# A change to a kernel

A Trainium2 kernel in raw Bass. Each change is traced through the code before it is run; then its result is given, and at the end why.

## The inputs

From the reference program:

~~~python
D_MODEL = 1024
BATCH = 1
SEQ = 256
DEPTH = 1
DEC_BATCH = 8
DEC_SEQ = 16
PAST_LEN = 128
CHUNK = 64
D_MIX = D_MODEL
D_RET = D_MIX // 2
D_CONV = D_MIX - D_RET
N_RET_HEADS = 4
HEAD_DIM = D_RET // N_RET_HEADS
CONV_W = 3
N_EXPERTS = 32
TOP_K = 4
D_FF = D_MODEL
SWIGLU_LIMIT = 7.0
SWIGLU_ALPHA = 1.702
ROPE_BASE = 10000.0
LN_EPS = 1e-5
GN_EPS = 1e-5
MOE_BLOCK = 128
DEEPNORM_ALPHA = (2.0 * DEPTH) ** 0.25
DEEPNORM_BETA = (8.0 * DEPTH) ** -0.25
D_IN_PROJ = 4 * D_RET + 3 * D_CONV
kernel_name = "hybrid_retention_shortconv_moe_step"
_drawn_inputs = setup_inputs
def setup_inputs(seed: int = 0) -> dict:
    key = jax.random.key(seed)
    ks = jax.random.split(key, 24)
    f32 = jnp.float32
    nrm = lambda k, shape, scale: jax.random.normal(k, shape, f32) * scale
    return {
        "x_prompt": nrm(ks[0], (BATCH, SEQ, D_MODEL), 1.0),
        "x_sample": nrm(ks[1], (DEC_BATCH, DEC_SEQ, D_MODEL), 1.0),
        "state_retention": nrm(ks[2], (DEPTH, DEC_BATCH, N_RET_HEADS, HEAD_DIM, HEAD_DIM), 0.3),
        "state_conv": nrm(ks[3], (DEPTH, DEC_BATCH, CONV_W - 1, D_CONV), 1.0),
        "w_in": nrm(ks[4], (DEPTH, D_MODEL, D_IN_PROJ), D_MODEL ** -0.5),
        "beta_ret": 1.0 + nrm(ks[5], (DEPTH, D_RET), 0.02),
        "beta_conv": 1.0 + nrm(ks[6], (DEPTH, D_CONV), 0.02),
        "conv_w": nrm(ks[7], (DEPTH, CONV_W, D_CONV), CONV_W ** -0.5),
        "conv_b": nrm(ks[8], (DEPTH, D_CONV), 0.02),
        "w_out": nrm(ks[9], (DEPTH, D_MIX, D_MODEL), D_MIX ** -0.5 * DEEPNORM_BETA),
        "ln1_g": 1.0 + nrm(ks[10], (DEPTH, D_MODEL), 0.02),
        "ln1_b": nrm(ks[11], (DEPTH, D_MODEL), 0.02),
        "w_router": nrm(ks[12], (DEPTH, D_MODEL, N_EXPERTS), D_MODEL ** -0.5),
        "b_router": nrm(ks[13], (DEPTH, N_EXPERTS), 0.01),
        "w_gu": nrm(ks[14], (DEPTH, N_EXPERTS, D_MODEL, 2 * D_FF), D_MODEL ** -0.5),
        "b_gu": nrm(ks[15], (DEPTH, N_EXPERTS, 2 * D_FF), 0.01),
        "w_down": nrm(ks[16], (DEPTH, N_EXPERTS, D_FF, D_MODEL), D_FF ** -0.5 * DEEPNORM_BETA),
        "b_down": nrm(ks[17], (DEPTH, N_EXPERTS, D_MODEL), 0.01),
        "ln2_g": 1.0 + nrm(ks[18], (DEPTH, D_MODEL), 0.02),
        "ln2_b": nrm(ks[19], (DEPTH, D_MODEL), 0.02),
    }
def setup_inputs(seed=0):
    import zlib
    import numpy as np
    out = dict(_drawn_inputs(seed))
    spreads = {}
    factors = {'beta_ret': 4.618,
     'beta_conv': 3.648,
     'conv_b': 3.727,
     'b_router': 3.477,
     'b_gu': 8.0,
     'b_down': 8.0,
     'ln2_g': 2.895,
     'ln2_b': 2.841}
    for name, (base, spread) in spreads.items():
        noise = np.random.default_rng([zlib.crc32(name.encode()), seed]).standard_normal(out[name].shape)
        drawn = base * np.exp(spread * noise) if base else spread * noise
        out[name] = __import__('jax').numpy.asarray(drawn.astype(out[name].dtype))
    for name, factor in factors.items():
        out[name] = (out[name] * factor).astype(out[name].dtype)
    return out
~~~

## The kernel

This version passes the check below. Parts that the changes do not touch are left out, as marked.

~~~python
import math
from contextlib import ExitStack
import numpy as np
import concourse.bass as bass
from concourse import mybir
F32 = mybir.dt.float32
BF16 = mybir.dt.bfloat16
F32R = mybir.dt.float32r
I32 = mybir.dt.int32
U32 = mybir.dt.uint32
ALU = mybir.AluOpType
ACT = mybir.ActivationFunctionType
AXX = mybir.AxisListType.X
D = 1024
KC = D // 128
SEQ, STREAMS, STEP = 256, 8, 16
PAST = 128
T = SEQ + STREAMS * STEP
NT = T // 128
PT = SEQ // 128
DR = 512
H, HD = 4, 128
# ... lines 23 to 25 left out
E = 32
TOPK = 4
FF = 1024
LIMIT = 7.0
FAR = 4096.0
# ... lines 31 to 33 left out
SLOTS = 64
# ... lines 35 to 37 left out
NB = E + OV
# ... lines 39 to 53 left out
SIDE = EARLY + LATE
FIRST_FILLS = PAIR_PIECES - len(SIDE)
# ... lines 56 to 61 stand in the diff
    [0, 128, 1 + SLOTS, 128, 8, 96, 1, 32, OV, MORE]).tolist()
C_W = C_HALF + OV // 4
M_COS, M_SIN, M_QD, M_KD = np.cumsum([0, NT * 64, NT * 64, H * STEP]).tolist()
M_W = M_KD + NT * H
def constants():
# ... lines 67 to 79 left out
    lg = np.log(gamma)
# ... lines 81 to 100 left out
def build(nc, x_tok, x_t, s_ret, conv_in, w_in, w_out, chan, beta_ret, ln1, ln2, w_router, b_router,
# ... lines 102 to 104 left out
    with es:
        def sb(name, shape, dt=F32, ctx=es):
            return ctx.enter_context(nc.sbuf_tensor(name, shape, dt))
        def sem(name):
            return es.enter_context(nc.semaphore(name))
# ... lines 110 to 121 left out
        cst = sb("cst", [128, C_W])
        biasp = sb("biasp", [3 * E, 3 * D], BF16)
        sel_all = sb("sel_all", [3 * E, NB])
        rank_all = sb("rank_all", [128, NT, NB])
# ... lines 126 to 131 left out
        rstd = sb("rstd", [128, NT])
# ... lines 133 to 135 left out
        ident = cst[:, C_ID:C_ID + 128]
        banks = es.enter_context(nc.psum_tensor("bank", [128, 8, 512], F32))
        bank = [banks[:, i, :] for i in range(8)]
        mix = ExitStack()
        with ExitStack() as early:
            x_hi = sb("x_hi", [128, KC, T], F32R, early)
        xt = sb("xt", [128, KC, T], ctx=mix)
# ... lines 143 to 156 left out
        chn = sb("chn", [128, CT, 5], ctx=mix)
        btr = sb("btr", [128, H], ctx=mix)
        cin = sb("cin", [128, CT, STREAMS, 2], ctx=mix)
        ust = sb("ust", [128, CT, 2 + 2 * STREAMS], ctx=mix)
        gst = sb("gst", [128, NT, H, 6], ctx=mix)
        gmv = sb("gmv", [128, NT, H, 2], ctx=mix)
        gve = sb("gve", [128, NT, H], ctx=mix)
        grs = sb("grs", [128, NT, H], ctx=mix)
# ... lines 165 to 173 stand in the diff
        def carve(words):
            cut[0] += words
# ... lines 176 to 187 stand in the diff
        x_landed = hflat.rearrange("p (k t) -> p k t", k=KC)
        scores = hflat[:, 0:H * 512].rearrange("p (h n) -> p h n", h=H)
# ... lines 190 to 192 left out
        late_out, late_sum = hflat[:, 2048:2560], hflat[:, 2560:3072]
        late_small = rank_all[:, :, :].rearrange("p t n -> p (t n)")
        small = [0]
        def late(*shape):
            words = math.prod(shape)
            small[0] += words
            assert small[0] <= NT * NB
# ... lines 200 to 206 stand in the diff
        mixed_hi = x_hi
        mix.close()
        with ExitStack() as early:
            early_rooms = sb("early_rooms", [128, len(EARLY), PW], ctx=early)
# ... lines 211 to 219 left out
        onehot = sb("onehot", [128, NT, 128])
# ... lines 221 to 248 left out
        dve_step = sem("dve_step")
# ... lines 250 to 268 left out
        half_gathered, first_xg, first_xg_v = map(sem, ("half_gathered", "first_xg", "first_xg_v"))
        h_t, h_t_out = sem("h_t"), sem("h_t_out")
        mixed_hi_ready, mixed_lo_ready, mix_low_mm = sem("mixed_hi_ready"), sem("mixed_lo_ready"), sem("mix_low_mm")
        out_hi_ready, out_lo_ready = sem("out_hi_ready"), [sem(f"out_lo_ready{n}") for n in range(2)]
        logit_mm, lg_out, nm_ready, exp_ready, mask_ready = map(
            sem, ("logit_mm", "lg_out", "nm_ready", "exp_ready", "mask_ready"))
        rank_mm, r_t, r_t_out = map(sem, ("rank_mm", "r_t", "r_t_out"))
        first_slots, gates_out = sem("first_slots"), sem("gates_out")
# ... lines 277 to 283 left out
        act_tr, act_t_ready, out_ready = map(sem, ("act_tr", "act_t_ready", "out_ready"))
        oo_hi_ready, oo_lo_ready = sem("oo_hi_ready"), sem("oo_lo_ready")
# ... lines 286 to 294 stand in the diff
        comb_banks = (2, 3, 4, 2, 3, 4)
        def mixer_room(i):
# ... lines 297 to 299 left out
        def out_words(n, c):
            return mixer_room(IN_PIECES + 2 * n + c // 4), slice((c % 4) * 512, (c % 4 + 1) * 512)
# ... lines 302 to 346 left out
        def _(sp):
# ... lines 348 to 368 left out
            def load_mixer_tables():
                sp.dma_start(cst[:, :], consts).then_inc(cst_in, 16)
# ... lines 371 to 445 left out
            def pair_pieces(first, ea, eb, odd, early=False):
                for j, units in runs:
# ... lines 448 to 450 left out
                    else:
                        sp.wait_ge(piece_used, first + (j + units - WIDE))
# ... lines 453 to 491 left out
            first_room(HIGH_ROOMS[1][1])
# ... lines 493 to 499 stand in the diff
                sp.wait_ge(piece_used, MIX_PIECES + piece_of[g - WIDE] + 1)
# ... lines 501 to 503 left out
            for a in range(2):
                pair = ASIDE_PAIRS + 1 + a
                pair_pieces(MIX_PIECES + PAIR_PIECES * pair, 2 * pair, 2 * pair + 1, odd=a == 1, early=True)
# ... lines 507 to 523 left out
        def _(pe):
# ... lines 525 to 672 left out
            def wout(t, chunks):
# ... lines 674 to 686 left out
                elif c == KC - 1:
                    mm.then_inc(mix_mm, 1)
            def transpose_h(t, n):
                pe.wait_ge(h_raw, NT * n + t + 1)
                for c in range(4 * n, 4 * n + 4):
# ... lines 692 to 723 stand in the diff
                    mm = pe.matmul(bank[6 + c // 4][:, (c % 4) * 128:(c % 4 + 1) * 128],
                                   hid[:, t, c * 128:(c + 1) * 128], onehot[:, t, :],
# ... lines 726 to 731 stand in the diff
                        pe.matmul(bank[2 * a + n][64 * hf:64 * hf + 64, :], sel[:, a, :],
                                  biasp[:, n * FF + hf * 512:n * FF + (hf + 1) * 512], start=True, stop=False)
# ... lines 734 to 745 left out
            logits(0, 0)
            wout(NT - 1, (5,))
# ... lines 748 to 772 stand in the diff
            def count_before():
                pe.wait_ge(more_ready, 1)
                pe.matmul(bank[4][0:3 * E, 1:2], cst[0:E, C_TRIR:C_TRIR + 96], ovt[0:E, 0:1], start=True, stop=True)
                pe.matmul(bank[4][0:1, 2:3], ovt[0:E, 0:1], ones[0:E, 0:1], start=True, stop=True)\
# ... lines 777 to 821 left out
            def run_landed(j, units, turn, odd):
# ... lines 823 to 828 left out
                pe.wait_ge(slot_full[g % WIDE], 16 * per_turn * turn + 16 * once)
# ... lines 830 to 840 left out
            def gate_up(a, turn, odd, between):
                for c in range(KC):
                    if c in between:
                        between[c]()
                    if turn is None:
                        w = landed(GU_PIECES * a + c)
                    elif c % GU_RUN == 0:
                        w_run = run_landed(GU_PIECES * a + c, GU_UNITS, turn, odd).rearrange("p (k n) -> p k n", n=2 * FF)
                    if turn is not None:
                        w = w_run[:, c % GU_RUN, :]
                    for n in range(2):
                        for hf in range(2):
                            col = n * FF + hf * 512
                            mm = pe.matmul(bank[2 * a + n][64 * hf:64 * hf + 64, :],
                                           xg[:, c, 64 * a:64 * a + 64], w[:, col:col + 512],
                                           start=False, stop=(c == KC - 1))
                    mm.then_inc(piece_used, 1)
            def down(a, turn, odd, between):
# ... lines 859 to 862 left out
                for c in range(KC):
# ... lines 864 to 870 left out
                    if c % run == 0:
                        if type(turn) is tuple and j in LATE:
                            w = side_landed(turn[0], j)
                        else:
                            if odd and j == PAIR_PIECES - DN_UNITS:
                                pe.wait_ge(last_low_full, 16 * turn + 16)
# ... lines 877 to 888 left out
            def last_down(turn):
# ... lines 890 to 894 left out
                for c in range(KC):
# ... lines 896 to 900 left out
                    elif c == DN_RUN:
                        pe.wait_ge(last_low_full, 16 * turn + 16)
# ... lines 903 to 913 left out
                    for k, q in order:
# ... lines 915 to 919 left out
                        if (k, q) == (KC - 1, 0):
                            mm.then_inc(late_pe, 1)
                    if c % 2 == 1:
# ... lines 923 to 937 stand in the diff
                if e == 0:
                    pe.wait_ge(late_act, act_values)
                for t in range(NT):
                    for hf in range(2):
                        mm = pe.matmul(bank[6 + e][64 * hf:64 * hf + 64, :], onehot[:, t, 64 * e:64 * e + 64],
                                       xy[:, t, hf * 512:(hf + 1) * 512], start=(t == 0), stop=(t == NT - 1))
                mm.then_inc(late_pe, 1)
            def last_norm_rows(n, p):
# ... lines 946 to 949 left out
                else:
                    pe.wait_ge(late_act, act_gain)
# ... lines 952 to 972 stand in the diff
            def combine(p, parts, then_gates=None):
                pe.wait_ge(oo_lo_ready, 2 * p + 2)
# ... lines 975 to 988 left out
            def pair(turn, odd=False, tables=False, last=False):
                first = turn is None
                p = 0 if first else turn[0] if type(turn) is tuple else 2 * turn + ASIDE_PAIRS + (2 if odd else 1)
                if last:
                    pe.wait_ge(late_act, act_offset)
                if not first:
                    pe.wait_ge(sel_ready, p + 1)
# ... lines 996 to 1003 stand in the diff
                    pe.wait_ge(onehot_ready, 1)
                    gates()
                    count()
                if not first:
                    pe.wait_ge(y_added, 6 * p)
                gate_up_bias(1)
                gate_up(1, turn, odd, {4: lambda: transpose_act(0, p, 2 if first else DN_RUN)}
                        | ({1: lambda: late_rows(0), 2: lambda: late_rows(1)} if last else {})
# ... lines 1012 to 1021 left out
                if last:
                    last_down(turn)
                else:
                    down(1, turn, odd, {})
                if first:
                    pe.wait_ge(tab_ready, 1)
# ... lines 1028 to 1035 stand in the diff
            less = (ASIDE_PAIRS + 3) // 2
            twos = pe.value_load(ntab[0:1, 1:2], min_val=E // 4 - less, max_val=NB // 4 - less)
            with pe.Fori(0, twos) as turn:
                pair(turn, odd=False)
                pair(turn, odd=True)
            pair(twos, odd=False, tables=True)
            pair(twos, odd=True, last=True)
        @block.scalar
        def _(act):
# ... lines 1045 to 1047 left out
            def high_parts(*halves):
                for n in halves:
# ... lines 1050 to 1059 left out
                    act.copy(w_parts[:, n % PARTS, 0, :], w).then_inc(w_hi_ready, 1)
            for k in range(KC):
# ... lines 1062 to 1065 left out
                act.copy(x_hi[:, k, :], x_landed[:, k, :]).then_inc(x_hi_ready, 1)
# ... lines 1067 to 1073 left out
            for t in range(NT):
                tok_done(act, 3, t)
                act.copy(vv[:, t, :], bank[3 + t][:, :]).then_inc(v_out, 1)
# ... lines 1077 to 1084 left out
            for c in range(CT):
                chan_done(act, 4, c)
                act.copy(z[:, c, 0:T], bank[chan_banks[c]][:, 0:T]).then_inc(c_out, 1)
            def out_high_parts(n, chunks):
                for c in chunks:
# ... lines 1090 to 1092 left out
                    act.copy(out_hi(n, c), room(r)[:, o]).then_inc(out_hi_ready, 1)
# ... lines 1094 to 1104 left out
            act.copy(kk[:, 0, :], bank[3][:, :]).then_inc(stp_out, 1)
# ... lines 1106 to 1124 left out
            for h, b in enumerate((0, 3, 2, 1)):
# ... lines 1126 to 1129 left out
                act.copy(mixed_hi[:, h, :], qkt[:, h, :]).then_inc(mixed_hi_ready, 1)
            act.wait_ge(piece_used, IN_PIECES)
            act.dma_start(xy[:, :, :], x_tok.rearrange("(t p) n -> p t n", p=128)).then_inc(x_in, 16)
            for c in range(CT):
                act.wait_ge(conv_ready, c + 1)
                act.copy(mixed_hi[:, H + c, :], qkt[:, H + c, :]).then_inc(mixed_hi_ready, 1)
            out_high_parts(1, range(KC))
            act.wait_ge(piece_used, IN_PIECES + 2)
            for n in range(2):
# ... lines 1139 to 1145 stand in the diff
                act.wait_ge(row_shift, t + 1)
                for n in range(2):
# ... lines 1148 to 1159 stand in the diff
            act.wait_ge(router_in, 64)
            act.wait_ge(half_gathered, 1)
            for c in range(4):
                act.activation(xg[:, c, :], bank[6][:, c * 128:(c + 1) * 128], ACT.Identity, scale=ln1_t[:, 0, c:c + 1],
                               bias=ln1_t[:, 1, c:c + 1]).then_inc(first_xg, 1)
            def copy_gates(n):
                act.wait_ge(gt_mm, n)
                act.copy(gt[:, :], bank[5][:, 0:T])
                for a in range(2):
                    r = slice(64 * a, 64 * a + 64)
                    act.copy(gate_s[r, :], bank[5][r, T + a:T + a + 1]).then_inc(gt_ready, 1)
# ... lines 1171 to 1177 left out
            def copy_act_t(p, a):
                act.wait_ge(act_tr, 2 * p + a + 1)
                act.copy(act_t[:, a, :, :].rearrange("p k n -> p (k n)"), bank[5][:, :]).then_inc(act_t_ready, 1)
            def norm_tables(n):
                for hf in range(2):
                    act.wait_ge(late_pe, (pe_gain, pe_offset)[n][hf])
                    ins = act.copy(lnp[:, n, hf * 512:(hf + 1) * 512], bank[hf][:, :])
                ins.then_inc(late_act, 1)
            def pair(p, first=False, tables=False):
# ... lines 1187 to 1189 left out
                for a in range(2):
# ... lines 1191 to 1196 left out
                    if first and a == 0:
                        act.wait_ge(r_t, 1)
                        act.copy(tr[:, 0, :], bank[6][0:E, 0:T]).then_inc(r_t_out, 1)
                        act.copy(tr[:, 1, :], bank[7][0:E, 0:T]).then_inc(r_t_out, 1)
                for a in range(2):
                    act.wait_ge(piece_used, PAIR_PIECES * p + MIX_PIECES + 2 * GU_PIECES + DN_PIECES * (a + 1))
                    for hf in range(2):
                        act.copy(oo_raw[64 * a:64 * a + 64, hf, :],
# ... lines 1205 to 1207 left out
                    if a == (1 if first else 0):
                        for i in range(2):
                            act.wait_ge(gathered if i else gathered_low, p + 1)
                            act.copy(xg[:, 4 * i:4 * i + 4, :].rearrange("p k n -> p (k n)"), bank[6 + i][:, :])\
# ... lines 1212 to 1220 stand in the diff
                    act.wait_ge(late_pe, pe_rows[e])
                    act.copy(late_x[e], bank[6 + e][:, :]).then_inc(late_act, 1)
                copy_act_t(p, 0)
                act.wait_ge(late_act, act_offset)
                for hf in range(2):
                    r = slice(64 * hf, 64 * hf + 64)
                    ins = act.copy(late_gb[r, :, :], lnp[r, :, hf * 512:(hf + 1) * 512])
                ins.then_inc(late_act, 1)
                activations(p, 1)
                copy_act_t(p, 1)
                act.wait_ge(late_act, act_values)
                act.wait_ge(piece_used, PAIR_PIECES * p + MIX_PIECES + 2 * GU_PIECES + DN_PIECES)
                act.activation(late_out, bank[down_banks[0]][:, :], ACT.Copy, scale=late_val[:, 0, 2:3])\
                    .then_inc(late_act, 1)
# ... lines 1235 to 1242 left out
        def _(pool):
# ... lines 1244 to 1288 left out
            pool.wait_ge(late_dve, dve_index)
            pool.wait_ge(rows_stored, 16 * (NT + 1))
            for e, done in enumerate((late_sum, up_c[:, :])):
                pool.wait_ge(late_dve, dve_rows[e])
# ... lines 1293 to 1295 left out
        def _(dve):
            chain = [0]
            def link(ins):
                chain[0] += 1
                ins.then_inc(dve_step, 1)
                dve.wait_ge(dve_step, chain[0])
# ... lines 1302 to 1307 left out
            for n, (dst, b) in enumerate(((qo, 0), (qo, 1), (qo, 2), (kk, 3), (kk, 4), (kk, 5))):
# ... lines 1309 to 1319 left out
                for s in range(2):
                    ins = dve.tensor_tensor(ps[:, :, s, :], src[:, :, 1 - s, :], sin.to_broadcast([128, H, 64]), ALU.mult)
                link(ins)
                dve.tensor_tensor(out[:, :, 0, :], pc[:, :, 0, :], ps[:, :, 0, :], ALU.subtract)
                ins = dve.tensor_tensor(out[:, :, 1, :], pc[:, :, 1, :], ps[:, :, 1, :], ALU.add)
                ins.then_inc(rotated, 1)
# ... lines 1326 to 1331 left out
            for n in (1, 2):
                for m in range(n, 3):
                    r = slice(E * m, E * (m + 1))
                    ins = dve.tensor_tensor(bias32[r, :], bias32[r, :], biasp[r, :], ALU.subtract)
                    link(ins)
                    ins = dve.tensor_copy(biasp[r, :], bias32[r, :])
                    if n < m:
                        link(ins)
            ins.then_inc(bias_split, 1)
# ... lines 1341 to 1362 left out
            for t in range(NT):
                ins = dve.tensor_tensor(kk[:, t, :].rearrange("p (h d) -> p h d", h=H),
# ... lines 1365 to 1367 left out
            ins.then_inc(kd_ready, 1)
# ... lines 1369 to 1375 left out
            for t in range(NT):
                for h in range(H):
                    ins = dve.bn_stats(gst[:, t, h, :], bank[t][:, h * 128:(h + 1) * 128])
                link(ins)
                for h in range(H):
                    ins = dve.bn_aggr(gmv[:, t, h, :], gst[:, t, h, :])
                link(ins)
                dve.tensor_scalar_add(gve[:, t, :], gmv[:, t, :, 1], EPS).then_inc(gn_var, 1)
            for t in range(NT):
                dve.wait_ge(gn_rstd, t + 1)
                for h in range(H):
                    ins = dve.tensor_scalar(qo[:, t, h * 128:(h + 1) * 128], bank[t][:, h * 128:(h + 1) * 128],
                                            gmv[:, t, h, 0:1], grs[:, t, h:h + 1], ALU.subtract, ALU.mult)
                ins.then_inc(o_free, 1)
# ... lines 1390 to 1416 left out
            for tap in (1, 2):
                if tap > 1:
                    link(ins)
                for c in range(CT):
                    ins = dve.scalar_tensor_tensor(z[:, c, :], u[:, c, tap:tap + ZW], chn[:, c, tap:tap + 1],
# ... lines 1422 to 1443 left out
            def residual(t, n):
# ... lines 1445 to 1452 left out
                ins = dve.bn_stats(stat[:, t, n, :], hid[:, t, o])
                if n == 1:
                    link(ins)
            def logit_offset(t):
                dve.wait_ge(ln_rstd, t + 1)
                dve.scalar_tensor_tensor(shift[:, t:t + 1], mv[:, t, 0:1], -1.0, rstd[:, t:t + 1], ALU.mult, ALU.mult)\
                    .then_inc(row_shift, 1)
                dve.wait_ge(row_shift, t + 1)
                link(dve.scalar_tensor_tensor(lg[:, t, :], wr_sum[:, 0, :], shift[:, t:t + 1], wr_sum[:, 1, :],
                                              ALU.mult, ALU.add))
            def router_sums():
                dve.wait_ge(wr_ready, 2)
                dve.reduce_sum(wr_sum[:, :, :].rearrange("p r e -> p (r e)"),
                               wr_parts.rearrange("p k r e -> p (r e) k"), AXX).then_inc(wr_sum_in, 1)
# ... lines 1467 to 1471 left out
            def gain_and_offset():
                dve.wait_ge(ln1_in, 32)
                for t in range(NT):
                    ins = dve.tensor_tensor(hid[:, t, :], hid[:, t, :], lnp[:, 0, :], ALU.mult)
# ... lines 1476 to 1494 stand in the diff
                link(dve.tensor_tensor(ex[:, t, :], ex[:, t, :], msk[:, t, :], ALU.mult))
                link(dve.reduce_sum(gs[:, t, 0:1], ex[:, t, :], AXX))
                link(dve.reciprocal(gs[:, t, 1:2], gs[:, t, 0:1]))
                dve.tensor_scalar(gate_all[:, t, 0:E], ex[:, t, :], gs[:, t, 1:2], None, ALU.mult)\
                    .then_inc(gates_out, 1)
            def first_pair_slots(t0, t1):
                dve.wait_ge(rank_mm, t1)
                n = t1 - t0
                link(dve.scalar_tensor_tensor(rank_all[:, t0:t1, 0:E], bank[3][:, t0 * E:t1 * E]
                                              .rearrange("p (t e) -> p t e", t=n), 1.0, msk[:, t0:t1, :],
                                              ALU.add, ALU.mult))
                dve.tensor_tensor(onehot[:, t0:t1, :].rearrange("p t (a s) -> p t a s", a=2),
                                  cst[:, C_IOTA + 1:C_IOTA + 1 + SLOTS].unsqueeze(1).unsqueeze(1)
                                  .to_broadcast([128, n, 2, SLOTS]),
                                  rank_all[:, t0:t1, 0:2].unsqueeze(3).to_broadcast([128, n, 2, SLOTS]),
                                  ALU.is_equal).then_inc(first_slots, 1)
            def rows_of(n):
                dve.tensor_copy(sel[:, :, :], sel_all[:, bass.ds(2 * n, 2)].unsqueeze(2)
                                .to_broadcast([3 * E, 2, SLOTS])).then_inc(sel_ready, 1)
            def down_rows_of(n):
                dve.tensor_copy(sel_down[:, :, :], sel_all[:, bass.ds(2 * n, 2)].unsqueeze(2)
                                .to_broadcast([3 * E, 2, SLOTS])).then_inc(sel_down_ready, 1)
            out_low_parts(0, range(4, KC))
            mixed_low(*range(KC))
            out_low_parts(1, range(KC))
# ... lines 1520 to 1525 stand in the diff
            link(dve.tensor_copy(sel_all[:, 0:E], cst[0:3 * E, C_SEL:C_SEL + E]))
# ... lines 1527 to 1530 left out
            logit_offset(0)
            residual(1, 1)
            row_stats(1, 2)
            logit_offset(1)
# ... lines 1535 to 1544 stand in the diff
            for c in range(4, KC):
                dve.tensor_scalar(xg[:, c, :], bank[7][:, (c - 4) * 128:(c - 3) * 128], ln1_t[:, 0, c:c + 1],
                                  ln1_t[:, 1, c:c + 1], ALU.mult, ALU.add).then_inc(first_xg_v, 1)
# ... lines 1548 to 1551 left out
            link(dve.tensor_tensor(msk3[:, 0:E], msk[:, 0, :], msk[:, 1, :], ALU.add))
# ... lines 1553 to 1558 left out
            def more_blocks():
# ... lines 1560 to 1562 left out
                dve.reduce_sum(more, thr_w, AXX).then_inc(more_ready, 1)
# ... lines 1564 to 1613 left out
            def late_tables(p):
# ... lines 1615 to 1617 left out
                for t in range(NT):
                    ins = dve.tensor_scalar(late_tab[:, t, 1:2], cst[:, C_EC:C_EC + 1], 2.0, 256.0 * t - FAR,
# ... lines 1620 to 1624 left out
                dve.sem_inc(late_dve, 1)
            def row_norm(t):
                for n in range(2):
                    ins = dve.bn_stats(stat[:, t, n, :], xy[:, t, n * 512:(n + 1) * 512])
                link(ins)
                row_stats(t, NT + t + 1)
            def norm_early(t):
                dve.wait_ge(late_act, act_gain)
# ... lines 1633 to 1637 left out
                dve.wait_ge(late_act, act_offset)
                for n in range(2):
                    o = slice(n * 512, (n + 1) * 512)
                    dve.wait_ge(y_centred, 2 * t + n + 1)
                    dve.scalar_tensor_tensor(xy[:, t, o], xy[:, t, o], rstd[:, t:t + 1], lnp[:, 1, o],
                                             ALU.mult, ALU.add).then_inc(y_done, 1)
            def row_index():
                dve.wait_ge(late_act, act_values)
                for e in range(2):
                    ins = dve.tensor_tensor(late_idx[:, e:e + 1], late_val[:, e, e:e + 1], late_half, ALU.add)
# ... lines 1648 to 1655 stand in the diff
                dve.scalar_tensor_tensor(done, s, late_rstd[:, e:e + 1], late_gb[:, 1, :], ALU.mult, ALU.add)\
                    .then_inc(late_dve, 1)
# ... lines 1658 to 1667 stand in the diff
                        dve.wait_ge(late_pe, pe_half)
                    else:
                        dve.wait_ge(piece_used, PAIR_PIECES * p + MIX_PIECES + PAIR_PIECES)
# ... lines 1671 to 1677 stand in the diff
                    late_tables(p)
                if not first:
                    add_outputs(p - 1, second)
                if last:
# ... lines 1682 to 1684 left out
                if first:
                    dve.wait_ge(gates_out, NT)
                    dve.wait_ge(first_slots, 2)
                    gates_of(0)
                for a in range(2):
# ... lines 1690 to 1701 left out
                    if a == 0:
# ... lines 1703 to 1706 left out
                        if last:
                            dve.wait_ge(late_pe, pe_rows[1])
# ... lines 1709 to 1728 left out
def kernel(x_prompt, x_sample, state_retention, state_conv, w_in, beta_ret, beta_conv, conv_w, conv_b, w_out,
# ... lines 1730 to 1736 left out
    c, m, dmask, _ = constants()
# ... lines 1738 to 1759 left out
~~~

## The check

Each version is built for the chip and then run in the instruction-level simulator with its race detector on. The run must end, and the outputs must be finite and agree with the reference within bounds. A version can fail by a data race, a semaphore race, a deadlock, NaN or inf, wrong values, a read of memory that it has not written, or a refusal by the build. The simulator fills memory that was never written with NaN and refuses most reads of bytes that still belong to an earlier tile.

## Change 1, to the kernel above

~~~diff
--- before.py
+++ after.py
@@ -56,6 +56,9 @@
 ASIDE_PAIRS = 3
 ASIDE_FILLS = PAIR_PIECES - len(LATE)
 OLD_ROOMS = WIDE - RING + 1
+H_T, PART = ((1, 2), (4, 5), (6, 8)), (3, 7, 9)
+H_T_OUT, PART_OUT = ((1, 2), (4, 5), (7, 8)), (3, 6, 9)
+FAR_UP = 3.0e38
 CW = SEQ + 2 + STREAMS * (STEP + 2)
 ZW = CW - 2
 C_ID, C_IOTA, C_TRI, C_BM, C_TRIR, C_EC, C_SEL, C_OV, C_THR, C_HALF = np.cumsum(
@@ -165,9 +168,9 @@
         wr = sb("wr", [128, KC, E], ctx=mix)
         br = sb("br", [128, E], ctx=mix)
         nm1 = sb("nm1", [128, NT], ctx=mix)
-        ix8 = sb("ix8", [128, NT, 8], U32, ctx=mix)
         gs = sb("gs", [128, NT, 2], ctx=mix)
         m8 = sb("m8", [128, NT, 8], ctx=mix)
+        top = sb("top", [128, NT, 8], ctx=mix)
         wr_parts = gg[:, NT - 1, :].rearrange("p (k r e) -> p k r e", r=2, e=E)
         room = vv[:, :, :].rearrange("p a b -> p (a b)")
         cut = [0]
@@ -176,12 +179,15 @@
             assert cut[0] <= NT * DR
             return room[:, cut[0] - words:cut[0]]
         ones = carve(128)
-        lg, ex, msk = (carve(NT * E).rearrange("p (t e) -> p t e", t=NT) for _ in range(3))
+        ex, msk = (carve(NT * E).rearrange("p (t e) -> p t e", t=NT) for _ in range(2))
+        lgw = carve(NT * (E + 4)).rearrange("p (t e) -> p t e", t=NT)
+        lg = lgw[:, :, 0:E]
+        rest = carve(E + 4)
         msk3 = carve(3 * E)
-        picks = carve(TOPK * E).rearrange("p (k e) -> p k e", k=TOPK)
         tr_room = carve(2 * T)
         tr = tr_room[0:E, :].rearrange("p (r t) -> p r t", r=2)
         wr_sum = tr_room[:, 0:2 * E].rearrange("p (r e) -> p r e", r=2)
+        part = tr_room[:, 2 * E:2 * E + NT * 128].rearrange("p (t n) -> p t n", t=NT)
         ovt = carve(6 + MORE + 4 * OV)[0:3 * E, :]
         half = carve(2 + OV // 4)[0:1, :]
         hflat = hid[:, :, :].rearrange("p a b -> p (a b)")
@@ -200,7 +206,7 @@
             v = late_small[:, small[0] - words:small[0]]
             return v if len(shape) == 1 else v.rearrange("p (a b) -> p a b", a=shape[0])
         late_same, late_tab, late_val = late(SLOTS), late(NT, 4), late(2, 4)
-        late_stat, late_mv, late_ve, late_rstd = late(2, 12), late(2, 2), late(2), late(2)
+        late_stat, late_mv, late_ve, late_rstd = late(2, 24), late(2, 2), late(2), late(2)
         late_half, late_in = late(1), late(NT)
         dm = lnp[:, :, :].rearrange("p a b -> p (a b)")
         qT, kT = qkt[:, 0:H, :], qkt[:, H:2 * H, :]
@@ -286,9 +292,9 @@
         comb_mm, y_added = sem("comb_mm"), sem("y_added")
         y_centred, y_done = sem("y_centred"), sem("y_done")
         late_pe, late_act, late_dve, late_stored = map(sem, ("late_pe", "late_act", "late_dve", "late_stored"))
-        pe_gain, pe_offset, pe_slots, pe_rows, pe_cross, pe_half, pe_moments = (1, 2), (3, 4), 5, (6, 7), 8, 10, (9, 11)
+        pe_gain, pe_offset, pe_slots, pe_rows, pe_cross, pe_half = (1, 2), (3, 4), 5, (6, 7), 8, 9
         act_gain, act_offset, act_values, act_rows, act_split, act_scaled = 1, 2, 3, (4, 5), 6, 7
-        dve_table, dve_index, dve_stats, dve_rows = 1, 2, (3, 5), (4, 6)
+        dve_table, dve_index, dve_rows = 1, 2, (3, 4)
         last_banks = (5, 7)
         down_banks = (4, 5)
         chan_banks = (4, 5, 7, 6)
@@ -493,7 +499,7 @@
             first_room(free + 3)
             sp.wait_ge(h_raw, 2 * NT)
             first_side(LATE[3])
-            sp.wait_ge(logit_mm, NT)
+            sp.wait_ge(h_t, PART[NT - 1])
             for j in EARLY:
                 first_side(j)
             for g in range(WIDE, FIRST_FILLS):
@@ -692,32 +698,36 @@
                     mm = pe.transpose(bank[mix_banks[t][n]][:, (c % 4) * 128:(c % 4 + 1) * 128],
                                       hid[:, t, c * 128:(c + 1) * 128], ident)
                 mm.then_inc(h_t, 1)
-            logit_banks = (5, 6, 5)
+            part_at, logit_at = ((5, 0), (5, 128), (2, 128)), ((6, 2 * E), (5, 256), (2, 0))
             def logits(t, n):
+                b, o = part_at[t]
                 if t == 1:
+                    pe.wait_ge(h_t_out, PART_OUT[0])
+                pe.wait_ge(h_t_out, H_T_OUT[t][n])
+                for c in range(4 * n, 4 * n + 4):
+                    q = slice(32 * (c % 4), 32 * (c % 4) + 32)
+                    mm = pe.matmul(bank[b][q, o:o + 128], wr_parts[:, c, 0, :], xt[:, c, t * 128:(t + 1) * 128],
+                                   start=(n == 0), stop=(n == 1))
+                if n == 1:
+                    mm.then_inc(h_t, 1)
+            def logit_sum(t):
+                b, o = logit_at[t]
+                if t == 0:
                     pe.wait_ge(wr_sum_out, 1)
-                elif t == 2:
-                    pe.wait_ge(lg_out, 1)
-                pe.wait_ge(h_t_out, 2 * t + n + 1)
-                for c in range(4 * n, 4 * n + 4):
-                    mm = pe.matmul(bank[logit_banks[t]][:, 0:E], xt[:, c, t * 128:(t + 1) * 128], wr_parts[:, c, 0, :],
-                                   start=(c == 0), stop=(c == KC - 1))
-                if n == 1:
-                    mm.then_inc(logit_mm, 1)
+                pe.wait_ge(h_t_out, PART_OUT[t])
+                pe.matmul(bank[b][:, o:o + E], part[:, t, :], cst[:, C_SEL:C_SEL + E], start=True, stop=True)\
+                    .then_inc(logit_mm, 1)
             def router_sums():
                 pe.wait_ge(wr_sum_in, 1)
                 pe.matmul(bank[6][:, 0:2 * E], ones, wr_sum[:, :, :].rearrange("p r e -> p (r e)"),
                           start=True, stop=True).then_inc(wr_sum_mm, 1)
             def ranks(t):
+                pe.wait_ge(mask_ready, t + 1)
                 for q in range(t):
                     pe.matmul(bank[3][:, t * E:(t + 1) * E], ones, msk[:, q, :], start=(q == 0), stop=False)
                 mm = pe.matmul(bank[3][:, t * E:(t + 1) * E], cst[:, C_TRI:C_TRI + 128], msk[:, t, :],
                                start=(t == 0), stop=True)
                 mm.then_inc(rank_mm, 1)
-            def early_ranks():
-                pe.wait_ge(mask_ready, 2)
-                ranks(0)
-                ranks(1)
             def gather_first(t, chunks):
                 pe.wait_ge(norm_ready, 2 * t + 2)
                 for c in chunks:
@@ -726,6 +736,10 @@
                                    start=(t == 0 and c % 4 == 0), stop=(t == NT - 1), skip_group_check=True)
                     if t == NT - 1 and c % 4 == 3:
                         mm.then_inc(half_gathered, 1)
+            def first_columns(c):
+                if c == 1:
+                    gather_first(2, range(6, KC))
+                pe.wait_ge(first_xg_v if c >= 4 else first_xg, c % 4 + 1)
             def gate_up_bias(a):
                 for n in range(2):
                     for hf in range(2):
@@ -748,25 +762,29 @@
             logits(0, 1)
             transpose_h(1, 0)
             wout(NT - 1, (6,))
+            logit_sum(0)
             transpose_h(1, 1)
             wout(NT - 1, (7,))
             logits(1, 0)
             transpose_h(2, 0)
             logits(1, 1)
             transpose_h(2, 1)
-            logits(2, 0)
             pe.wait_ge(sel_ready, 1)
             gate_up_bias(0)
-            early_ranks()
+            logit_sum(1)
+            logits(2, 0)
+            ranks(0)
             logits(2, 1)
             pe.wait_ge(first_slots, 1)
-            gather_first(0, range(KC))
-            gather_first(1, range(5))
-            pe.wait_ge(mask_ready, 3)
+            gather_first(0, range(2))
+            logit_sum(2)
+            gather_first(0, range(2, KC))
+            ranks(1)
             ranks(2)
-            gather_first(1, range(5, KC))
             pe.wait_ge(first_slots, 2)
-            gather_first(2, range(KC))
+            gather_first(1, range(KC))
+            pe.wait_ge(first_slots, 3)
+            gather_first(2, range(6))
             def count():
                 pe.wait_ge(counts_in, 1)
                 pe.matmul(bank[4][0:3 * E, 0:1], msk3, ones[:, 0:1], start=True, stop=True).then_inc(cnt_mm, 1)
@@ -923,15 +941,11 @@
                         mm.then_inc(piece_used, 1)
             def late_slots():
                 pe.wait_ge(late_dve, dve_table)
-                for e in range(2):
-                    for hf in range(2):
-                        for t in range(NT):
-                            pe.matmul(bank[6 + e][64 * hf:64 * hf + 64, 0:4], onehot[:, t, 64 * e:64 * e + 64],
-                                      late_tab[:, t, :], start=(t == 0), stop=(t == NT - 1))
-                for hf in range(2):
-                    for t in range(NT):
-                        mm = pe.matmul(bank[5][64 * hf:64 * hf + 64, 0:SLOTS], onehot[:, t, 0:64],
-                                       onehot[:, t, 64:128], start=(t == 0), stop=(t == NT - 1))
+                for t in range(NT):
+                    pe.matmul(bank[6][:, 0:4], onehot[:, t, :], late_tab[:, t, :], start=(t == 0), stop=(t == NT - 1))
+                for t in range(NT):
+                    mm = pe.matmul(bank[5][0:64, 0:SLOTS], onehot[:, t, 0:64], onehot[:, t, 64:128],
+                                   start=(t == 0), stop=(t == NT - 1))
                 mm.then_inc(late_pe, 1)
             row_ones = cst[0:1, C_IOTA + 1:C_IOTA + 2].to_broadcast([1, 128])
             def late_rows(e):
@@ -952,21 +966,12 @@
                 for hf in range(2):
                     pe.matmul(bank[hf][:, :], row_ones, lnp[0:1, n, hf * 512:(hf + 1) * 512], start=True, stop=True)\
                         .then_inc(late_pe, 1)
-            def late_stats(e):
-                pe.wait_ge(late_dve, dve_stats[e])
-                w = 6 * (1 + e)
-                for half in range(2):
-                    for hf in range(2):
-                        mm = pe.matmul(bank[1 + e][64 * hf:64 * hf + 64, w * half:w * half + w],
-                                       ident[:, 64 * half:64 * half + 64], late_stat[:, e, 0:w], start=True, stop=True)
-                mm.then_inc(late_pe, 1)
             def late_cross():
                 pe.wait_ge(late_act, act_scaled)
                 for hf in range(2):
                     r = slice(64 * hf, 64 * hf + 64)
                     mm = pe.matmul(bank[0][r, :], late_same[r, :], late_out[r, :], start=True, stop=True)
                 mm.then_inc(late_pe, 1)
-                late_stats(0)
             def upper_and_combine(p):
                 pe.wait_ge(xg_ready, 2 * p)
                 combine(p - 1, range(NT))
@@ -996,8 +1001,7 @@
                     gate_up_bias(0)
                 if not first:
                     pe.wait_ge(xg_ready, 2 * p - 1)
-                gate_up(0, turn, odd, {c: lambda c=c: pe.wait_ge(first_xg_v if c >= 4 else first_xg, c % 4 + 1)
-                                       for c in range(KC)} if first else
+                gate_up(0, turn, odd, {c: lambda c=c: first_columns(c) for c in range(KC)} if first else
                         {4: lambda: upper_and_combine(p), 6: lambda: combine_and_slots(p)} if last else
                         {4: lambda: upper_and_combine(p), 6: lambda: combine(p - 1, range(NT, 2 * NT), p)})
                 if first:
@@ -1028,8 +1032,6 @@
                     pe.wait_ge(h_ready, NT)
                     pe.wait_ge(onehot_ready, 2 * p + 2)
                     gather()
-                if last:
-                    late_stats(1)
             pair(None)
             for n in range(1, ASIDE_PAIRS + 1):
                 pair((n,))
@@ -1139,7 +1141,7 @@
                 act.dma_start(lnp[:, n, :], ln1[n:n + 1, :].to_broadcast([128, D])).then_inc(ln1_in, 16)
             act_banks = ((0, 1), (3, 7), (2, 4))
             def copy_h_t(t, n):
-                act.wait_ge(h_t, 2 * t + n + 1)
+                act.wait_ge(h_t, H_T[t][n])
                 act.copy(xt[:, 4 * n:4 * n + 4, t * 128:(t + 1) * 128],
                          bank[act_banks[t][n]][:, :].rearrange("p (k n) -> p k n", k=4)).then_inc(h_t_out, 1)
             def norm_rows(t):
@@ -1148,12 +1150,22 @@
                     o = slice(n * 512, (n + 1) * 512)
                     act.activation(hid[:, t, o], hid[:, t, o], ACT.Identity, scale=rstd[:, t:t + 1],
                                    bias=shift[:, t:t + 1]).then_inc(norm_ready, 1)
-            for t in range(NT):
-                copy_h_t(t, 0)
-                copy_h_t(t, 1)
-                if t:
-                    norm_rows(t - 1)
-            norm_rows(NT - 1)
+            def copy_part(t):
+                act.wait_ge(h_t, PART[t])
+                b, o = ((5, 0), (5, 128), (2, 128))[t]
+                act.copy(part[:, t, :], bank[b][:, o:o + 128]).then_inc(h_t_out, 1)
+            copy_h_t(0, 0)
+            copy_h_t(0, 1)
+            norm_rows(0)
+            copy_part(0)
+            copy_h_t(1, 0)
+            copy_h_t(1, 1)
+            copy_part(1)
+            copy_h_t(2, 0)
+            copy_h_t(2, 1)
+            copy_part(2)
+            norm_rows(1)
+            norm_rows(2)
             for t in range(NT):
                 act.wait_ge(nm_ready, t + 1)
                 act.activation(ex[:, t, :], lg[:, t, :], ACT.Exp, bias=nm1[:, t:t + 1]).then_inc(exp_ready, 1)
@@ -1212,9 +1224,12 @@
                                 .then_inc(xg_ready, 1)
             def last_pair_of(p):
                 act.wait_ge(late_pe, pe_slots)
-                for e in range(2):
-                    act.copy(late_val[:, e, :], bank[6 + e][:, 0:4])
-                act.copy(late_same, bank[5][:, 0:SLOTS]).then_inc(late_act, 1)
+                for hf in range(2):
+                    r = slice(64 * hf, 64 * hf + 64)
+                    for e in range(2):
+                        act.copy(late_val[r, e, :], bank[6][64 * e:64 * e + 64, 0:4])
+                    ins = act.copy(late_same[r, :], bank[5][0:64, 0:SLOTS])
+                ins.then_inc(late_act, 1)
                 activations(p, 0)
                 act.wait_ge(xg_ready, 2 * p)
                 for e in range(2):
@@ -1476,19 +1491,17 @@
                 link(ins)
                 for t in range(NT):
                     dve.tensor_tensor(hid[:, t, :], hid[:, t, :], lnp[:, 1, :], ALU.add).then_inc(h_ready, 1)
-            iota = cst[:, C_IOTA:C_IOTA + E]
             def choose(t):
+                b, o = ((6, 2 * E), (5, 256), (2, 0))[t]
                 dve.wait_ge(logit_mm, t + 1)
-                dve.scalar_tensor_tensor(lg[:, t, :], bank[(5, 6, 5)[t]][:, 0:E], rstd[:, t:t + 1], lg[:, t, :],
+                dve.scalar_tensor_tensor(lg[:, t, :], bank[b][:, o:o + E], rstd[:, t:t + 1], lg[:, t, :],
                                          ALU.mult, ALU.add).then_inc(lg_out, 1)
                 dve.wait_ge(lg_out, t + 1)
                 link(dve.max(m8[:, t, :], lg[:, t, :]))
                 dve.tensor_scalar(nm1[:, t:t + 1], m8[:, t, 0:1], -1.0, None, ALU.mult).then_inc(nm_ready, 1)
-                link(dve.max_index(ix8[:, t, :], m8[:, t, :], lg[:, t, :]))
-                for k in range(TOPK):
-                    ins = dve.tensor_scalar(picks[:, k, :], iota, ix8[:, t, k:k + 1], None, ALU.is_equal)
-                link(ins)
-                dve.reduce_sum(msk[:, t, :], picks.rearrange("p k e -> p e k"), AXX).then_inc(mask_ready, 1)
+                link(dve.tensor_copy(top[:, t, 0:TOPK], m8[:, t, 0:TOPK]))
+                link(dve.match_replace(rest, top[:, t, :], lgw[:, t, :], FAR_UP))
+                dve.tensor_tensor(msk[:, t, :], rest[:, 0:E], lg[:, t, :], ALU.not_equal).then_inc(mask_ready, 1)
                 dve.wait_ge(mask_ready, t + 1)
             def softmax(t):
                 dve.wait_ge(exp_ready, t + 1)
@@ -1520,6 +1533,8 @@
             dve.wait_ge(x_in, 16)
             dve.wait_ge(router_in, 64)
             link(dve.memset(ones, 1.0))
+            dve.memset(top[:, :, TOPK:8], -FAR_UP)
+            link(dve.memset(lgw[:, :, E:E + 4], -FAR_UP))
             router_sums()
             for t in range(NT):
                 residual(t, 0)
@@ -1535,10 +1550,11 @@
             choose(0)
             residual(2, 1)
             row_stats(2, 3)
+            logit_offset(2)
+            first_pair_slots(0, 1)
             choose(1)
-            logit_offset(2)
-            first_pair_slots(0, 2)
             choose(2)
+            first_pair_slots(1, 2)
             first_pair_slots(2, 3)
             dve.wait_ge(router_in, 64)
             dve.wait_ge(half_gathered, 2)
@@ -1648,8 +1664,10 @@
                 ins.then_inc(late_dve, 1)
             def late_norm(e, done):
                 s = bank[(6, 3)[e]][:, :]
-                dve.wait_ge(late_pe, pe_moments[e])
-                link(dve.bn_aggr(late_mv[:, e, :], bank[1 + e][:, 0:12 * (1 + e)]))
+                w = 6 * (1 + e)
+                dve.tensor_copy(late_stat[0:64, e, w:2 * w], late_stat[64:128, e, 0:w])
+                link(dve.tensor_copy(late_stat[64:128, e, w:2 * w], late_stat[0:64, e, 0:w]))
+                link(dve.bn_aggr(late_mv[:, e, :], late_stat[:, e, 0:2 * w]))
                 dve.tensor_scalar_add(late_ve[:, e:e + 1], late_mv[:, e, 1:2], EPS).then_inc(ln_var, 1)
                 link(dve.scalar_tensor_tensor(s, s, late_mv[:, e, 0:1], late_gb[:, 0, :], ALU.subtract, ALU.mult))
                 dve.wait_ge(ln_rstd, 2 * NT + e + 1)
@@ -1658,10 +1676,10 @@
             def late_outputs(p):
                 dve.wait_ge(late_act, act_scaled)
                 link(dve.tensor_tensor(bank[6][:, :], late_out, late_x[0], ALU.add))
-                dve.bn_stats(late_stat[:, 0, 0:6], bank[6][:, :]).then_inc(late_dve, 1)
+                link(dve.bn_stats(late_stat[:, 0, 0:6], bank[6][:, :]))
+                late_norm(0, late_sum)
                 dve.wait_ge(late_pe, pe_cross)
                 link(dve.tensor_tensor(late_x[1], late_x[1], bank[0][:, :], ALU.add))
-                late_norm(0, late_sum)
                 for q in range(2):
                     o = slice(256 * q, 256 * q + 256)
                     if q == 0:
@@ -1671,7 +1689,7 @@
                     link(dve.scalar_tensor_tensor(bank[3][:, o], bank[last_banks[q]][:, 0:256], late_val[:, 1, 3:4],
                                                   late_x[1][:, o], ALU.mult, ALU.add))
                     ins = dve.bn_stats(late_stat[:, 1, 6 * q:6 * q + 6], bank[3][:, o])
-                ins.then_inc(late_dve, 1)
+                link(ins)
                 late_norm(1, up_c[:, :])
             def pair(p, first=False, second=False, last=False):
                 if last:
~~~

### Trace

1. Hunks in order.
- Constants: `H_T`, `PART`, `H_T_OUT`, `PART_OUT` and `FAR_UP` are added.
- SBUF: `ix8` gives way to `top`. `picks` gives way to `lgw` (36 columns a tile) and `rest`. `part` is cut from `tr_room`. `late_stat` doubles to (2, 24).
- Late constants: `pe_half` 9, `dve_rows` (3, 4); `pe_moments` and `dve_stats` are gone.
- SP: waits on `h_t` 9 instead of `logit_mm`.
- PE: logits in four 32-row quadrants of banks 5, 5, 2, then `logit_sum` in banks 6, 5, 2. `ranks` waits per tile, and the gather order changes. `first_columns` is new, `late_slots` is compacted and `late_stats` removed.
- ACT: a new copy order with `copy_part`, and new `late_val` and `late_same` copies.
- DVE: `choose` uses `match_replace`, the pads get memsets, the slot calls are split into (0,1), (1,2), (2,3), and the late moments come from copies.

2. Carved space. Before: 128 + 288 + 96 + 128 + 768 = 1408 words, plus `ovt` and `half`. After: 128 + 192 + 108 + 36 + 96 + 768 = 1328 plus the same two. `part` ends at 64 + 384 = 448 of 768 words. It fits.

3. Late space. The total is 64 + 12 + 8 + 48 + 4 + 2 + 2 + 1 + 3 = 144 words. `assert small[0] <= NT * NB` needs NB ≥ 48, that is OV ≥ 16. OV is left out, so this is not decided.

4. Do the `h_t` counts match? PE order: `transpose_h(0, ..)` gives 1 and 2, `logits(0,1)` 3, `transpose_h(1,0)` 4, `(1,1)` 5, `transpose_h(2,0)` 6, `logits(1,1)` 7, `transpose_h(2,1)` 8, `logits(2,1)` 9. That is `H_T` and `PART` exactly. ACT posts 1, 2, 3 (part), 4, 5, 6 (part), 7, 8, 9 (part), which matches `H_T_OUT` and `PART_OUT`.

5. Can this order lock? `logit_sum(0)` waits for `h_t_out` 3, and ACT reaches `copy_part(0)` after `norm_rows(0)`, which needs `row_shift` 1. DVE posts that in `logit_offset(0)`, ahead of `choose(0)` and `residual(1, 1)`. `choose(0)` needs `logit_mm` 1, and PE issues `logit_sum(0)` before the last `wout` that `residual(2, 1)` needs. Later, `logit_offset(2)` comes before `first_pair_slots(0, 1)`, whose `rank_mm` 1 needs only `mask_ready` 1. No cycle appears in the printed lines.

6. Partial logits. For c = 0..3 `start=True` writes quadrants 0..3, and c = 4..7 adds to them. The zero region is per bank and quadrant, so the four open groups do not disturb one another. Start partitions 0/32/64/96 are legal. `logits(1, 0)` writes bank 5 columns 128:256 only after `h_t_out` 3, so ACT has finished with that bank. `logit_sum(1)` in bank 5 waits for 6. `logits(2, 0)` in bank 2 waits for 7, after the copy of the transpose there.

7. The sum uses `cst[:, C_SEL:C_SEL + E]` over 128 rows, while the earlier use reads `cst[0:3 * E, ...]`. Are rows 96:128 filled with the identity too? The lines of `constants()` are left out; if they are zero, the c = 3 and 7 terms vanish and the values are wrong. Not decided.

8. Mask. `top` holds four maxima and four values -3.0e38; `lgw` has four pads of -3.0e38. `match_replace` takes the four maxima in columns 0:32 and the four pads in 32:36. Thus `rest[:, 0:E] != lg` is 1 at exactly four places. Pads and `top` are set by linked memsets before `choose(0)`. `rest` is reused only after `dve.wait_ge(mask_ready, t + 1)`. 3.0e38 is finite in fp32.

9. In-place `norm_rows(0)` overwrites `hid[:, 0]`. Both transposes of tile 0 are complete, because `copy_h_t(0, 1)` waited for `h_t` 2. Tiles 1 and 2 are normalised after `h_t` 9. Closed.

10. Bank 3, the ranks. First trip: PE `ranks(0)` waits for `mask_ready` 1 and writes columns 0:32. DVE `first_pair_slots(0, 1)` waits for `rank_mm` 1, reads the bank in a linked instruction, then posts `first_slots` 1. PE waits for `first_slots` 1 before `gather_first(0, range(2))` and so before `ranks(1)`. That read is ordered before the next write.

11. Middle trip: PE now issues `ranks(1)` then `ranks(2)` back to back. `ranks(1)` posts `rank_mm` 2. `ranks(2)` waits only for `mask_ready` 3, then writes bank 3 columns 64:96. DVE issues `choose(2)`, whose last instruction posts `mask_ready` 3, and then `first_pair_slots(1, 2)`: `dve.wait_ge(rank_mm, 2)` and a read of `bank[3][:, 32:64]`. What orders that read against the `ranks(2)` writes? PE waits for `first_slots` 2 only after `ranks(2)`. DVE waits for `rank_mm` 2, not 3. Nothing orders the two.

12. Does timing hide it? Both sides are released by the same event, `mask_ready` 3, if PE has finished `ranks(1)` by then. If PE is late, `rank_mm` 2 releases DVE while PE goes straight into `ranks(2)`. Either way a TensorE write and a VectorE read share bank 3 on all four quadrants. The Trainium skill's PSUM page says that such a pair collides even at disjoint columns, and that guarding must be by bank and quadrant. In the old order `first_pair_slots(0, 2)` stood before `choose(2)`, so `mask_ready` 3 ordered its read before `ranks(2)`. The move removed that.

13. Gathers. `gather_first(0, ..)` needs bank 6 free of the tile 0 logits; `first_slots` 1 follows `choose(0)`. `first_columns(1)` finishes chunks 6 and 7 in bank 7 and posts `half_gathered` 2, which DVE awaits before it reads bank 7. ACT needs only bank 6, complete at chunk 3. Tiles 1 and 2 wait for `first_slots` 2 and 3. Closed.

14. SP wait on `h_t` 9: `logits(2, 1)` is the last reader of `xt`, and matmuls complete in order. Which other mixer tensors the early rooms cover is not printed.

15. Late part. `late_pe` runs 1-4, 5, 6-7, 8 (cross), 9 (half); `late_dve` runs 1, 2, 3, 4. Both match. `late_slots` puts expert e in rows 64e of bank 6, and ACT copies those rows to both halves. The statistics are swapped across 64 partitions by DVE copies; the second is linked before `bn_aggr` reads two or four groups of 6. `link(dve.bn_stats(...))` precedes them. Closed.

16. Weighing. The counts, the mask, the quadrants and the late moments hold. Open on unprinted lines are the `C_SEL` rows, OV and which other mixer tensors the early rooms cover. The printed fault is bank 3: the DVE read for tile 1 and the PE rank writes for tile 2 are unordered on every schedule, so a detector that works by bank should report it before any output is compared. A detector that works by bytes only would let it through, since the columns are disjoint. The forecast is a PSUM bank conflict.

Verdict before the run: it fails with a data race (chance of passing: 32 in 100).

### Result

The version failed with a data race.

~~~text
PsumBankConflict: PSUM bank conflict (core 0): DVE READ(bank) and the earlier PE WRITE(bank) both use PSUM bank 3, partitions 0-31, and nothing orders them: the earlier instruction is PE instruction #902 and engine DVE is only synchronized with PE instructions through #899.
Prior Instruction I-1862 :  PE Matmult out=[dt.float32@bank_set+1600:[[4096, 128], [1, 32]]] in=[dt.float32@vv_set+288:[[1536, 128], [1, 32]], dt.float32@cst_set+193:[[493, 128], [1, 128]]] start_tensor_calc=False stop_tensor_calc=True tile_size=(128, 128) tile_position=(0, 0)  update:S[rank_mm]++1
Current Instruction I-4494 : DVE TensorScalarPtr wait:S[rank_mm]>=2 out=[dt.float32@rank_all_set+56:[[168, 128], [1, 32]]] in=[dt.float32@bank_set+1568:[[4096, 128], [1, 32]], 1, dt.float32@vv_set+256:[[1536, 128], [1, 32]]] op0=AluOpType.add reverse0=False op1=AluOpType.mult reverse1=False apply_transpose=False is_tensor_scalar_addr=False is_scalar_tensor_tensor=True is_tensor_tensor_scan=False negate_second_output=False  update:S[dve_step]++1
~~~

## Trying a fix

Step 11 found it: PE #902 is the tile 2 rank matmul, and the DVE read released by `rank_mm` 2 covers PE only through #899. `ranks(2)` must follow `first_slots` 2. The stale DVE wait for `first_slots` 2 before `gates_of(0)` should count all three calls.

~~~diff
--- before.py
+++ after.py
@@ -781,6 +781,6 @@
             gather_first(0, range(2, KC))
             ranks(1)
+            pe.wait_ge(first_slots, 2)
             ranks(2)
-            pe.wait_ge(first_slots, 2)
             gather_first(1, range(KC))
             pe.wait_ge(first_slots, 3)
@@ -1703,5 +1703,5 @@
                 if first:
                     dve.wait_ge(gates_out, NT)
-                    dve.wait_ge(first_slots, 2)
+                    dve.wait_ge(first_slots, NT)
                     gates_of(0)
                 for a in range(2):
~~~

`first_slots` 2 is posted after the linked read of bank 3, so the tile 2 rank writes now follow it. DVE needs only `rank_mm` 2 to post it, and `logit_sum(2)` already stands earlier, so no cycle forms. Three slot calls satisfy the DVE count. The `C_SEL` rows 96:128 remain unprinted and could still give wrong values; the late tables fit, since the message shows `rank_all` with 168 words. A pass is more likely than not. Chance of passing: 80 in 100.

The patched version passed the check.

The run confirms that `first_slots` 2, waited for before `ranks(2)`, orders the bank 3 read; the patched version was not run on a chip. This cures the fault by moving a wait. It gives up the back-to-back `ranks(1)` and `ranks(2)`, and tile 2's ranks also wait for the tile 1 `onehot` write. The hunk on the DVE wait cures nothing, and the try is wrong to say that the wait should count all three calls: DVE has already awaited `half_gathered` 2, which follows `first_slots` 3. The try also says that DVE needs only `rank_mm` 2 to post `first_slots` 2. DVE must first pass `choose(2)`, which waits for `logit_mm` 3; PE issues `logit_sum(2)` before the new wait, so there is still no cycle.

## Why change 1 failed

The deciding rule is in the message and in the Trainium skill's PSUM page: accesses by two engines to one bank and quadrant must be ordered, even at disjoint columns. Before change 1, `first_pair_slots(0, 2)` preceded `choose(2)`, so `mask_ready` 3 covered the read. PE's wait for `first_slots` 1 covered it as well: it stood before `ranks(2)`, and that one call read the ranks of tiles 0 and 1 before it posted. The split leaves `first_slots` 1 covering only the tile 0 read, and the new place of the tile 1 call, after `choose(2)`, takes it out of what `mask_ready` 3 covers.

A chip would be exposed too: that page gives PSUM_COLLISION, status 1004 and wrong read data when the two overlap. Whether they overlap there was not run.

The trace in hindsight. Steps 11 and 12 decided it, and they hold. Step 12 names only one of the two orders that the old code had; the wait for `first_slots` 1 was the other, and the split of the call removed it.

Step 5 goes wrong where it says `rank_mm` 1 "needs only `mask_ready` 1". PE reaches `ranks(0)` after its waits for `sel_ready` 1 and `h_t_out` 5, 6 and 7 as well. Its conclusion, no lock, was not contradicted: the patched version ran to the end.

Step 8 speaks of linked memsets for both the pads and `top`. Only the memset of the pads is linked; the one of `top` stands just before it in the same in-order queue, so its conclusion stays.

Step 3 left OV open. The message's row of `rank_all_set` is 168 words, so NB is 56 and OV 24, and 144 words fit. Step 7 left rows 96:128 of `C_SEL` open; the patched version keeps that read, so its values are good enough for the check. Step 14 rested on left-out lines.

To carry over. When a call that accesses a PSUM bank is split, or moves later past the instruction that posts a semaphore, check for each part which wait still holds back another engine's next access to the same bank and quadrant, disjoint columns included. One such wait is enough.
